# A change to a kernel

A Trainium2 kernel in raw Bass. Each change is traced through the code before it is run; then its result is given, and at the end why.

## The inputs

From the reference program:

~~~python
D_MODEL = 1024
BATCH = 1
SEQ = 1024
DEPTH = 1
MEM_LEN = 256
GROUP_WIDTH = 384
MIX_WIDTH = 4 * GROUP_WIDTH
SSD_HEAD_DIM = 64
SSD_HEADS = GROUP_WIDTH // SSD_HEAD_DIM
SSD_GROUPS = 2
SSD_STATE = 128
SSD_CONV = 4
SSD_CHUNK = 128
SSD_CONV_CH = GROUP_WIDTH + 2 * SSD_GROUPS * SSD_STATE
DT_MIN = 0.001
DT_MAX = 0.1
SC_WIDTH = 3
ATT_HEAD_DIM = 64
ATT_HEADS = 6
ATT_WIDTH = ATT_HEADS * ATT_HEAD_DIM
DILATED_PATTERNS = ((128, 1), (512, 4), (2048, 16))
CF_KERNEL = 31
IN_SIZES = (GROUP_WIDTH, SSD_CONV_CH, SSD_HEADS,
            GROUP_WIDTH, GROUP_WIDTH, GROUP_WIDTH,
            ATT_WIDTH, ATT_WIDTH, ATT_WIDTH,
            GROUP_WIDTH, GROUP_WIDTH)
N_IN = 6 * GROUP_WIDTH + SSD_CONV_CH + SSD_HEADS + 3 * ATT_WIDTH
CA_HEADS = 4
CA_HEAD_DIM = D_MODEL // CA_HEADS
N_EXPERT_GROUPS = 4
EXPERTS_PER_GROUP = 8
N_EXPERTS = N_EXPERT_GROUPS * EXPERTS_PER_GROUP
TOP_K = 2
EXPERT_HIDDEN = D_MODEL // 2
MOE_BLOCK = 256
RMS_EPS = 1e-6
LN_EPS = 1e-5
~~~

The reference program's inputs, by name, type and shape:

~~~text
x: float32 [1, 1024, 1024]
mem: float32 [1, 256, 1024]
norm_mix: float32 [1, 1024]
w_in: float32 [1, 1024, 4358]
ssd_conv_w: float32 [1, 4, 896]
ssd_conv_b: float32 [1, 896]
ssd_dt_bias: float32 [1, 6]
ssd_a_log: float32 [1, 6]
ssd_d: float32 [1, 6]
ssd_norm: float32 [1, 384]
sc_conv_w: float32 [1, 3, 384]
attn_q_norm: float32 [1, 64]
attn_k_norm: float32 [1, 64]
cf_conv_w: float32 [1, 31, 384]
cf_conv_b: float32 [1, 384]
cf_ln_g: float32 [1, 384]
cf_ln_b: float32 [1, 384]
w_out: float32 [1, 1536, 1024]
norm_ca: float32 [1, 1024]
norm_mem: float32 [1, 1024]
ca_wq: float32 [1, 1024, 1024]
ca_wkv: float32 [1, 1024, 2048]
ca_q_norm: float32 [1, 256]
ca_k_norm: float32 [1, 256]
ca_wo: float32 [1, 1024, 1024]
norm_ffn: float32 [1, 1024]
router_group_w: float32 [1, 1024, 4]
router_group_b: float32 [1, 4]
router_expert_w: float32 [1, 1024, 32]
router_expert_b: float32 [1, 32]
exp_w_gate: float32 [1, 32, 1024, 512]
exp_w_up: float32 [1, 32, 1024, 512]
exp_w_down: float32 [1, 32, 512, 1024]
~~~

## The kernel

This version passes the check below. Parts that the changes do not touch are left out, as marked.

~~~python
from collections import namedtuple
from contextlib import ExitStack
import numpy as np
import concourse.bass as bass
import concourse.mybir as mybir
from concourse.alu_op_type import AluOpType as ALU
F32 = mybir.dt.float32
I32 = mybir.dt.int32
ACT = mybir.ActivationFunctionType
LN_EXP = "natural_log_exp_and_others"
AX = mybir.AxisListType.X
ds = bass.ds
P = 128
D = 1024
SEQ = 1024
MEM = 256
KD = D // P
NT = SEQ // P
GW = 384
GT = GW // P
HEADS = 6
# ... lines 22 to 24 left out
CF_K, SSD_K, SC_K = 31, 4, 3
CA_H, CA_D = 4, 256
NG, EPG = 4, 8
NE = NG * EPG
EH = 512
RMS_EPS, LN_EPS = 1e-6, 1e-5
BIG = 1.0e30
TOK_COLS = 4 * GW + HEADS
NFEAT = 3 * XBC_T + 1
# ... lines 34 to 36 left out
PC = {}
# ... lines 38 to 41 left out
    PC[_n] = _at
# ... lines 43 to 55 left out
AT_QT, AT_KT, AT_V, AT_Z, AT_DT = 10240, 13312, 16384, 19456, 22528
AT_B = 22592
ARENA = 53100
# ... lines 59 to 64 left out
def cut(ap, t):
    return ap[:, ds(t, 1), :].rearrange("p o n -> p (o n)")
# ... lines 67 to 83 left out
def phase_tokens(nc, e):
    A = e.A
    HT = A(AT_HT, KD, SEQ)
    QT, KT = A(AT_QT, GT, SEQ), A(AT_KT, GT, SEQ)
    V, Z, DT = A(AT_V, NT, GW), A(AT_Z, NT, GW), A(AT_DT, NT, HEADS)
    at = AT_B
    W = A(at, KD, TOK_COLS); at += KD * TOK_COLS
    X = [A(at + D * p, D) for p in (0, 1)]; at += 2 * D
    H = [A(at + D * p, D) for p in (0, 1)]; at += 2 * D
    HC = [A(at + D * p, KD, P) for p in (0, 1)]; at += 2 * D
    Y = [A(at + 1536 * p, 1536) for p in (0, 1)]; at += 3072
    SQ = A(at, 2 * GW); at += 2 * GW
    junk = A(at, D); at += D
    TB = A(at, 1024); at += 1024
# ... lines 98 to 105 stand in the diff
    PQK = e.pair(3)
    PP = [e.PS[:, 2 + n, :] for n in range(3)]
    PDT = e.PS[:, 5, 0:HEADS]
    half = NT // 2
    with nc.Block() as block:
        @block.sync
        def _(sp):
            sp.dma_start(e.arena[:, AT_CONST:AT_PAR], e.d.consts).then_inc(S.const_ld, 16)
            sp.dma_start(e.par, e.d.par).then_inc(S.par_ld, 16)
# ... lines 115 to 126 stand in the diff
            sp.wait_ge(S.tab_st, 32)
        @block.gpsimd
        def _(g):
            tb = TB.bitcast(I32).rearrange("p (r c) -> p r c", c=4)
            g.memset(ZROW[0:1, :], 0.0).then_inc(S.tab_init, 1)
            g.memset(TB.bitcast(I32), 0).then_inc(S.tab_init, 1)
            g.wait_ge(S.tab_init, 2)
            g.memset(tb[:, :, 0:1], SEQ).then_inc(S.tab_init, 1)
            g.memset(tb[:, :, 1:2], SKIP).then_inc(S.tab_init, 1)
            prime(g, S.ht_copied)
            with g.Fori(0, half) as i:
                for p in (0, 1):
                    t = 2 * i + p
                    g.wait_ge(S.hT_ready, done(t))
                    g.tensor_copy(HT[:, :, ds(t * P, P)], HC[p]).then_inc(S.ht_copied, 1)
        @block.scalar
        def _(act):
# ... lines 144 to 148 left out
            def body(i, p, last):
                t = 2 * i + p
                if not last:
                    rms(1 - p, 16 * i + 16 * (p + 1))
                act.wait_ge(S.qk_psum, done(t - 2))
                for n in range(3):
                    act.wait_ge(S.proj_psum, done(t, 3, n))
                    act.activation(Y[p][:, 512 * n:512 * n + 512], PP[n], ACT.Copy).then_inc(S.y_ready, 1)
                act.drain()
                act.wait_ge(S.qss_ready, done(t))
                rstd(act, qr, qss, HD, e.eps_rms).then_inc(S.qr_ready, 1)
                act.activation(cut(Z, t), Y[p][:, 3 * GW:4 * GW], ACT.Copy)
                act.activation(cut(V, t), Y[p][:, 2 * GW:3 * GW], ACT.Copy)
                act.drain()
            act.preload_act_table_set(LN_EXP)
            prime(act, S.r_ready, (S.y_ready, 3), S.qr_ready)
            act.wait_ge(S.row_ld, 16)
# ... lines 166 to 170 left out
            body(half - 1, 1, True)
        @block.tensor
        def _(pe):
            def transposes(p, t):
                pe.wait_ge(S.h_ready, done(t))
                pe.wait_ge(S.hT_ready, done(t - 1))
# ... lines 177 to 186 stand in the diff
                    ins.then_inc(S.proj_psum, 1)
                pe.wait_ge(S.dt_done, done(t - 1))
                for k in range(KD):
                    ins = pe.matmul(PDT, HC[p][:, k, :], W[:, k, 4 * GW:TOK_COLS], start=k == 0, stop=k == KD - 1)
                ins.then_inc(S.dt_psum, 1)
                if not last:
                    transposes(1 - p, t + 1)
                pe.wait_ge(S.qn_ready, done(t))
                pe.wait_ge(S.qk_done, done(t - 1))
                for k in range(2 * GT):
                    ins = pe.transpose(PQK[:, k * P:(k + 1) * P], Y[p][:, k * P:(k + 1) * P], e.ident)
                ins.then_inc(S.qk_psum, 1)
# ... lines 199 to 206 stand in the diff
            body(half - 1, 1, True)
        @block.vector
        def _(v):
            def scale_h(p, t):
                v.wait_ge(S.r_ready, done(t))
                v.wait_ge(S.T_psum, done(t - 2))
                v.tensor_scalar(H[p], X[p], rs[:, p:p + 1], None, ALU.mult).then_inc(S.h_ready, 1)
            def evac_h(p, t):
                v.wait_ge(S.T_psum, done(t))
                v.wait_ge(S.ht_copied, done(t - 2))
                v.wait_ge(S.dt_psum, done(t - 2))
                v.tensor_tensor(HC[p], PH.rearrange("p (k n) -> p k n", n=P),
                                bc(e.pcol("g_mix", KD).unsqueeze(2), [P, KD, P]), ALU.mult).then_inc(S.hT_ready, 1)
            def body(i, p, last):
                t = 2 * i + p
                if not last:
                    scale_h(1 - p, t + 1)
                v.wait_ge(S.y_ready, done(t, 3, 1))
                v.tensor_tensor(SQ, Y[p][:, 0:2 * GW], Y[p][:, 0:2 * GW], ALU.mult)
                v.drain()
                v.tensor_reduce(qss, SQ.rearrange("p (h n) -> p h n", n=HD), AX, ALU.add).then_inc(S.qss_ready, 1)
                v.wait_ge(S.qr_ready, done(t))
                newton(v, qr, qss, qt, HD)
                yq = Y[p][:, 0:2 * GW].rearrange("p (h n) -> p h n", n=HD)
                v.tensor_tensor(yq, yq, bc(qr.unsqueeze(2), [P, 12, HD]), ALU.mult).then_inc(S.qn_ready, 1)
                if not last:
                    evac_h(1 - p, t + 1)
                v.wait_ge(S.dt_psum, done(t))
                v.tensor_tensor(cut(DT, t), PDT, e.rowp("dt_b", HEADS), ALU.add).then_inc(S.dt_done, 1)
                v.wait_ge(S.qk_psum, done(t))
                for n, (T, g) in enumerate(((QT, "att_q"), (KT, "att_k"))):
                    ins = v.tensor_scalar(T[:, :, ds(t * P, P)], PQK[:, n * GW:(n + 1) * GW].rearrange("p (k n) -> p k n", n=P),
                                          e.pcol(g, 1), None, ALU.mult)
                ins.then_inc(S.qk_done, 1)
                v.drain()
# ... lines 242 to 253 left out
            body(half - 1, 1, True)
def phase_features(nc, e):
    A = e.A
    HT, Z = A(AT_HT, KD, SEQ), A(AT_Z, NT, GW)
    at = AT_B
# ... lines 259 to 282 stand in the diff
                for j in range(3):
                    load(2 * GT + 3 * c + j, j)
            with sp.Fori(0, XBC_T // 2) as i:
                for j in range(2):
                    load(5 * GT + 2 * i + j, j)
            load(NFEAT - 1, 0)
        @block.gpsimd
        def _(g):
# ... lines 291 to 295 left out
            g.sem_inc(S.pads, 1)
# ... lines 297 to 317 left out
        def _(act):
# ... lines 319 to 334 left out
            def xbc(m, i, j):
                act.wait_ge(S.acc_ready, done(m - 2))
                evac(5 * GT + m, j, XR[j][:, SSP:SSP + SEQ])
                act.wait_ge(S.acc_ready, done(m))
                act.activation(cut(XBC, m) if not isinstance(m, int) else XBC[:, m, :], AC[j], ACT.Silu).then_inc(S.silu_done, 1)
# ... lines 340 to 346 left out
        def _(v):
            def taps(out, src, w, K):
                for k in range(1, K):
                    v.drain()
# ... lines 351 to 377 stand in the diff
                v.tensor_scalar(AC[j], XR[j][:, 0:SEQ], col("ssd_w", m * SSD_K), col("ssd_b", m), ALU.mult, ALU.add)
                taps(AC[j], lambda k: XR[j][:, k:k + SEQ], lambda k: col("ssd_w", m * SSD_K + k), SSD_K).then_inc(S.acc_ready, 1)
                v.drain()
            with v.Fori(0, XBC_T // 2) as i:
# ... lines 382 to 384 left out
def phase_ssd(nc, e):
    A = e.A
# ... lines 387 to 389 left out
    at = e.at_XBC + XBC_T * SEQ
# ... lines 391 to 398 left out
    Y = A(at, HEADS, HD); at += GW
# ... lines 400 to 408 left out
    S = e.sems("ssd", "dt_abs dt_exp dt_one dt_ln a_exp da_ready xc_ready tr_psum xb_ready rd_ready cb_psum cb_read d_psum d_exp "
               "cs_exp mt_ready xdt_ready xdd_ready y_psum yo_psum st_psum y_read st_ready ss_ready r_ready yn_ready yT_psum yT_done")
# ... lines 411 to 550 left out
def phase_attention(nc, e):
    A = e.A
    QT, KT, V = A(AT_QT, GT, SEQ), A(AT_KT, GT, SEQ), A(AT_V, NT, GW)
    at = e.at_XBC
# ... lines 555 to 563 left out
    S = e.sems("att", "settled qkv_ready s_psum m_ready p_ready t_psum pt_ready o_psum o_read")
# ... lines 565 to 569 left out
    with nc.Block() as block:
# ... lines 571 to 649 left out
        def _(act):
# ... lines 651 to 659 left out
            def copy_out(j, s):
# ... lines 661 to 664 left out
                act.wait_ge(S.o_psum, done(g - 2))
# ... lines 666 to 673 left out
def phase_norm_cf(nc, e):
    A = e.A
    U2 = A(e.at_U2, GT, SEQ)
# ... lines 677 to 692 stand in the diff
        @block.tensor
        def _(pe):
            for h in range(2):
                for k in range(GT):
                    ins = pe.matmul(e.PS[:, h, :], e.ones, U2[:, k, 512 * h:512 * h + 512], start=k == 0, stop=k == GT - 1)
# ... lines 698 to 722 left out
        def _(act):
            for t in range(NT):
                act.wait_ge(S.at_psum, t + 1)
                act.activation(AT_T[:, :, t * P:(t + 1) * P], e.PS[:, 4 + t % 4, 0:GW].rearrange("p (k n) -> p k n", n=P), ACT.Copy).then_inc(S.at_done, 1)
            act.wait_ge(S.var_psum, 1)
            rstd(act, R, e.pair(1), GW, e.eps_ln).then_inc(S.r_ready, 1)
# ... lines 729 to 732 left out
def phase_out(nc, e):
    A = e.A
# ... lines 735 to 753 stand in the diff
                    sp.wait_ge(S.x1_ready, done(t - 2))
                    sp.dma_start(XI[p], e.d.x[ds(t * P, P), :]).then_inc(x_ld[p], 16)
        @block.gpsimd
        def _(g):
            prime(g, (S.cc_ready, len(CAT)))
            with g.Fori(0, NT // 2) as i:
                for p in (0, 1):
                    t = 2 * i + p
                    g.wait_ge(S.o_psum, done(t - 2))
                    for n, c in enumerate(CAT):
                        g.tensor_copy(CC[p][:, n * GT:(n + 1) * GT, :], c[:, :, ds(t * P, P)]).then_inc(S.cc_ready, 1)
        @block.scalar
        def _(act):
            pass
# ... lines 768 to 774 stand in the diff
                    pe.wait_ge(S.cc_ready, done(t, len(CAT)))
                    pe.wait_ge(S.x1_ready, done(t - 2))
                    for h in range(2):
                        for k in range(NC):
                            ins = pe.matmul(e.PS[:, 2 * p + h, :], CC[p][:, k, :], W[:, k, 512 * h:512 * h + 512], start=k == 0, stop=k == NC - 1)
                    ins.then_inc(S.o_psum, 1)
        @block.vector
        def _(v):
            prime(v, S.x1_ready)
            with v.Fori(0, NT // 2) as i:
                for p in (0, 1):
                    t = 2 * i + p
                    v.wait_ge(S.o_psum, done(t))
                    v.wait_ge(x_ld[p], 16 * i + 16)
                    v.tensor_tensor(cut(X1, t), e.pair(p), XI[p], ALU.add).then_inc(S.x1_ready, 1)
# ... lines 790 to 823 stand in the diff
            rstd(act, rs, ss, D, e.eps_rms).then_inc(S.r_ready, 1)
            for n in range(4):
                for m in range(2):
                    act.wait_ge(S.kv_psum, 2 * n + m + 1)
                    out = K[m][:, 512 * n:512 * n + 512] if n < 2 else VM[:, m, 512 * (n - 2):512 * (n - 1)]
                    act.activation(out, e.PS[:, 4 + (2 * n + m) % 2, :], ACT.Copy).then_inc(S.kv_out, 1)
            for m in range(2):
                act.wait_ge(S.kss_ready, m + 1)
                rstd(act, kr[m], ks[m], CA_D, e.eps_rms).then_inc(S.kr_ready, 1)
        @block.tensor
        def _(pe):
            for m in range(2):
                pe.wait_ge(S.h_ready, m + 1)
# ... lines 837 to 854 left out
        def _(v):
# ... lines 856 to 863 left out
            for m in range(2):
# ... lines 865 to 867 left out
                v.tensor_reduce(ks[m], H[m].rearrange("p (h n) -> p h n", n=CA_D), AX, ALU.add).then_inc(S.kss_ready, 1)
                v.wait_ge(S.kr_ready, m + 1)
                newton(v, kr[m], ks[m], kt, CA_D)
                kh = K[m].rearrange("p (h n) -> p h n", n=CA_D)
                v.tensor_tensor(kh, kh, bc(kr[m].unsqueeze(2), [P, CA_H, CA_D]), ALU.mult).then_inc(S.kn_ready, 1)
            for m in range(2):
                v.wait_ge(S.kT_psum, m + 1)
                for q in range(2):
                    v.tensor_scalar(KM.rearrange("p (h q) m -> p q h m", q=2)[:, q, :, m * P:(m + 1) * P],
                                    e.pair(m).rearrange("p (h q n) -> p q h n", q=2, n=P)[:, q], e.pcol("ca_k", 2)[:, q:q + 1], None, ALU.mult)
def phase_cross(nc, e):
# ... lines 879 to 888 stand in the diff
    SQ = A(at, D); at += D
# ... lines 890 to 895 left out
    RT = A(at, KD, P); at += D
# ... lines 897 to 904 stand in the diff
    heads = lambda ap: ap.rearrange("p (h n) -> p h n", n=CA_D)
    T_, Q_, S_, W_ = e.pair(0), e.pair(1), e.pair(2), e.pair(3)
    def steps(eng, start, body):
        start()
        with eng.Fori(0, NT // 2 - 1) as i:
# ... lines 910 to 912 left out
        body(NT - 1, 1, NT // 2 - 1, False, False)
# ... lines 914 to 924 stand in the diff
                    sp.wait_ge(S.h3_ready, done(t))
                    sp.dma_start(e.d.h3[ds(t * P, P), :], H3[p]).then_inc(h3_st[p], 16)
# ... lines 927 to 932 left out
        def _(act):
            def norm_h(t):
                act.wait_ge(S.h_ready, done(t - 1))
                act.sem_inc(S.settled, 1)
# ... lines 937 to 939 left out
            def q_out(t, h):
# ... lines 941 to 945 left out
            def exp(t):
# ... lines 947 to 957 left out
            def body(t, p, i, nxt, nxt2):
                act.wait_ge(S.pT_psum, done(t))
                act.activation(PT.rearrange("p k n -> p (k n)"), W_, ACT.Copy).then_inc(S.pT_ready, 1)
                if nxt:
                    act.wait_ge(S.qT_psum, done(t))
                    q_out(t + 1, 0)
                act.wait_ge(S.oT_psum, done(t))
                act.activation(OT.rearrange("p k n -> p (k n)"), T_, ACT.Copy).then_inc(S.oT_ready, 1)
                if nxt:
                    q_out(t + 1, 1)
                    q_norm(t + 1)
                if nxt2:
                    norm_h(t + 2)
                act.wait_ge(S.x_ready, done(t))
                act.sem_inc(S.settled, 1)
                act.activation(junk, cut(X1, t) if not isinstance(t, int) else X1[:, t, :], ACT.Square, accum_out=ss3)
                act.drain()
                rstd(act, rs3, ss3, D, e.eps_rms).then_inc(S.r3_ready, 1)
                if nxt:
                    exp(t + 1)
            steps(act, start, body)
        @block.tensor
        def _(pe):
# ... lines 981 to 992 left out
            def q_transposed(t):
                pe.wait_ge(S.qn_ready, done(t))
                pe.wait_ge(S.oT_ready, done(t - 1))
                transposes(T_, Q, S.qT_psum)
            def scores(t):
                pe.wait_ge(S.qT_ready, done(t))
# ... lines 999 to 1004 left out
            def start():
# ... lines 1006 to 1019 stand in the diff
                transposes(W_, PR, S.pT_psum)
                if nxt:
                    pe.wait_ge(S.hT_ready, done(t + 1))
                    project(Q_, HT, WQ, 0).then_inc(S.qa_psum, 1)
# ... lines 1024 to 1029 left out
                ins.then_inc(S.o_psum, 1)
# ... lines 1031 to 1060 left out
        def _(v):
# ... lines 1062 to 1109 left out
            def body(t, p, i, nxt, nxt2):
# ... lines 1111 to 1137 left out
                v.tensor_tensor(LG[:, t, :] if isinstance(t, int) else cut(LG, t), S_[:, 0:NG + NE], e.rowp("r_b", NG + NE), ALU.add).then_inc(S.lg_done, 1)
                v.drain()
            steps(v, start, body)
def phase_route(nc, e):
# ... lines 1142 to 1147 stand in the diff
        r = A(at, *s)
        at += n
        return r
    EL, OH1, OH2, AS, CUM, T = (new(NT, NE) for _ in range(6))
    OG, EG, TG = new(NT, NG), new(NT, NG), new(NT, NG)
# ... lines 1153 to 1155 left out
    CNT, CNI, NO, CO, TO, OL = new(NE), new(NE), new(NE), new(NE), new(NE, MAX_OVER + 1), new(4, MAX_OVER + 1)
    rowi, sloti = ROW.bitcast(I32), SLOT.bitcast(I32)
# ... lines 1158 to 1167 stand in the diff
                g.iota(rowi[:, k, :, 0:1], pattern=[[P, NT], [0, 1]], base=0, channel_multiplier=1)
                g.iota(rowi[:, k, :, 1:2], pattern=[[P, NT], [0, 1]], base=k * SEQ, channel_multiplier=1)
# ... lines 1170 to 1175 left out
            for k in range(2):
                for t in range(NT):
                    g.indirect_dma_start(out=e.d.tab, out_offset=bass.IndirectOffsetOnAxis(ap=sloti[:, k, t:t + 1], axis=0),
                                         in_=rowi[:, k, t, :], in_offset=None).then_inc(S.tab_st, 16)
            g.wait_ge(S.tab_st, 16 * 2 * NT)
# ... lines 1181 to 1195 left out
        def _(v):
# ... lines 1197 to 1203 left out
            def first(onehot, x, best, n, ranks, tmp):
# ... lines 1205 to 1285 left out
            v.tensor_scalar(N, N, float(NE * SEQ - P), None, ALU.min)
            v.drain()
            v.tensor_copy(OV.bitcast(I32)[:, 0, :], OV[:, 3, :])
            v.tensor_copy(OV.bitcast(I32)[:, 1, :], N)
            v.tensor_copy(OV.bitcast(I32)[:, 2, 0:1], CO[:, NE - 1:NE])
# ... lines 1291 to 1301 stand in the diff
    HT = [A(at + EH * p, EH // P, P) for p in (0, 1)]; at += 2 * EH
    Y = [A(at + D * p, D) for p in (0, 1)]; at += 2 * D
    assert at <= ARENA, at
    at = AT_HT
    XG = [A(at + D * p, D) for p in (0, 1)]; at += 2 * D
    IX = A(at, NE, 4); at += NE * 4
    IG = [A(at + 4 * p, 4) for p in (0, 1)]; at += 8
    IS = [A(at + 4 * p, 4) for p in (0, 1)]; at += 8
# ... lines 1310 to 1318 stand in the diff
    PGU = [(e.PS[:, 2 + 2 * p, :], e.PS[:, 3 + 2 * p, :]) for p in (0, 1)]
    last = NE // 2 - 1
# ... lines 1321 to 1328 left out
    with nc.Block() as block:
        @block.sync
        def _(sp):
            w = lambda src, x, n: src[ds(x, 1)].rearrange("o p (k n) -> p (o k) n", n=n)
            def load(x, p):
                sp.dma_start(W[p][0], w(e.d.w_gate, x, EH)).then_inc(wg_ld[p], 16)
# ... lines 1335 to 1343 stand in the diff
                    sp.wait_ge(S.gu_psum, done(x - 2))
                    load(x, p)
                    sp.wait_ge(S.y_psum, done(x - 2))
                    load_down(x, p)
        @block.gpsimd
        def _(g):
            def gather(x, p):
                g.wait_ge(S.xT_psum, done(x - 2))
                g.tensor_copy(IGI[p], IXI[:, ds(x, 1), :].rearrange("p o n -> p (o n)")).then_inc(S.ig_ready, 1)
                g.wait_ge(S.ig_ready, x + 1)
                g.sem_inc(S.settled, 1)
# ... lines 1355 to 1462 left out
    e.exp = dict(W=W[0], XT=XT[0], E=E_, HID=HID[0], HT=HT[0], Y=Y[0], XG=XG[0], IX=IX[:, 0, :])
def phase_overflow(nc, e):
    A = e.A
    b = e.exp
    W, XT, E_, HID, HT, Y, XG, IX = (b[k] for k in ("W", "XT", "E", "HID", "HT", "Y", "XG", "IX"))
# ... lines 1468 to 1470 left out
    S = e.sems("over", "settled w_ld ix_ld xg_ld y_st xT_psum xT_ready gu_psum g_silu hid_ready hT_psum hT_ready y_psum y_out")
# ... lines 1472 to 1480 left out
            def body(n):
                x = sp.value_load(OV[0:1, 0, ds(n, 1)], min_val=0, max_val=NE - 1)
                sp.wait_ge(S.y_out, n + 1)
                for m, (src, w) in enumerate(((e.d.w_gate, EH), (e.d.w_up, EH), (e.d.w_down, D))):
                    sp.dma_start(W[m], src[ds(x, 1)].rearrange("o p (k n) -> p (o k) n", n=w)).then_inc(S.w_ld, 16)
# ... lines 1486 to 1488 left out
            def body(n):
                row = g.value_load(OV[0:1, 1, ds(n, 1)], min_val=0, max_val=NE * SEQ - P)
                g.wait_ge(S.y_out, n + 1)
                g.dma_start(IX.bitcast(I32), e.d.tab[ds(row, P), :]).then_inc(S.ix_ld, 16)
                g.wait_ge(S.ix_ld, 16 * n + 16)
                g.sem_inc(S.settled, 1)
                g.indirect_dma_start(out=XG, out_offset=None, in_=e.d.h3,
                                     in_offset=bass.IndirectOffsetOnAxis(ap=IX.bitcast(I32)[:, 0:1], axis=0)).then_inc(S.xg_ld, 16)
                g.wait_ge(S.y_out, n + 2)
                g.sem_inc(S.settled, 1)
                g.indirect_dma_start(out=e.d.yc, out_offset=bass.IndirectOffsetOnAxis(ap=IX.bitcast(I32)[:, 1:2], axis=0), in_=Y,
                                     in_offset=None, bounds_check=2 * SEQ - 1, oob_is_err=False).then_inc(S.y_st, 16)
                g.wait_ge(S.y_st, 16 * n + 16)
                g.sem_inc(S.settled, 1)
# ... lines 1503 to 1505 left out
            def body(n):
                act.wait_ge(S.gu_psum, n + 1)
                act.activation(E_, G, ACT.Silu).then_inc(S.g_silu, 1)
                act.wait_ge(S.hT_psum, n + 1)
                act.activation(HT.rearrange("p k n -> p (k n)"), PH, ACT.Copy).then_inc(S.hT_ready, 1)
                act.wait_ge(S.y_psum, n + 1)
                act.activation(Y, PY, ACT.Copy, scale=IX[:, 2:3]).then_inc(S.y_out, 1)
# ... lines 1513 to 1516 left out
            def body(n):
                pe.wait_ge(S.xg_ld, 16 * n + 16)
                for k in range(KD):
                    ins = pe.transpose(PX[:, k * P:(k + 1) * P], XG[:, k * P:(k + 1) * P], e.ident)
                ins.then_inc(S.xT_psum, 1)
                pe.wait_ge(S.xT_ready, n + 1)
                pe.wait_ge(S.w_ld, 48 * n + 48)
                for m, out in enumerate((G, U)):
                    for k in range(KD):
                        ins = pe.matmul(out, XT[:, k, :], W[m][:, k, :], start=k == 0, stop=k == KD - 1)
                ins.then_inc(S.gu_psum, 1)
                pe.wait_ge(S.hid_ready, n + 1)
                for k in range(EH // P):
                    ins = pe.transpose(PH[:, k * P:(k + 1) * P], HID[:, k * P:(k + 1) * P], e.ident)
                ins.then_inc(S.hT_psum, 1)
                pe.wait_ge(S.hT_ready, n + 1)
                for h in range(2):
                    for k in range(EH // P):
                        ins = pe.matmul(PY[:, 512 * h:512 * h + 512], HT[:, k, :], W[2][:, k, 512 * h:512 * h + 512], start=k == 0, stop=k == EH // P - 1)
                ins.then_inc(S.y_psum, 1)
# ... lines 1537 to 1539 left out
            def body(n):
                v.wait_ge(S.xT_psum, n + 1)
                v.tensor_tensor(XT, PX.rearrange("p (k n) -> p k n", n=P), bc(e.pcol("g_ffn", KD).unsqueeze(2), [P, KD, P]), ALU.mult).then_inc(S.xT_ready, 1)
                v.wait_ge(S.g_silu, n + 1)
                v.tensor_tensor(HID, E_, U, ALU.mult).then_inc(S.hid_ready, 1)
            loop(v, body)
def phase_final(nc, e):
    A = e.A
    X1 = A(e.at_X1, NT, D)
    at = e.at_ca
    YC = [A(at + 2 * D * p, 2, D) for p in (0, 1)]; at += 4 * D
    O = [A(at + D * p, D) for p in (0, 1)]
    S = e.sems("fin", "y_ld0 y_ld1 added out_st0 out_st1")
# ... lines 1553 to 1581 left out
            def body(t, p, loads):
                v.wait_ge(y_ld[p], loads)
                v.tensor_tensor(O[p], cut(X1, t), YC[p][:, 0, :], ALU.add)
                v.drain()
                v.tensor_tensor(O[p], O[p], YC[p][:, 1, :], ALU.add).then_inc(S.added, 1)
# ... lines 1587 to 1592 left out
def build(nc, d):
# ... lines 1594 to 1596 left out
    with ctx:
        e.arena = ctx.enter_context(nc.sbuf_tensor("arena", [P, ARENA], F32))
        e.PS = ctx.enter_context(nc.psum_tensor("psum", [P, 8, 512], F32))
        def A(at, *shape):
            n = int(np.prod(shape))
            ap = e.arena[:, at:at + n]
            if len(shape) == 2:
                ap = ap.rearrange("p (a b) -> p a b", a=shape[0])
            elif len(shape) == 3:
                ap = ap.rearrange("p (a b c) -> p a b c", a=shape[0], b=shape[1])
            return ap
        def sems(phase, names):
            s = namedtuple(phase, names)(*[nc.alloc_semaphore(f"{phase}_{n}") for n in names.split()])
            e.used += list(s)
            return s
        e.A, e.sems = A, sems
# ... lines 1613 to 1615 left out
        e.par, e.row = A(AT_PAR, NPAR), A(AT_ROW, NROW)
# ... lines 1617 to 1621 left out
        e.at_XBC = e.at_YSC + GT * SEQ
        e.at_CAT_SSD, e.at_CAT_ATT, e.at_CAT_CF = AT_HT, AT_HT + GT * SEQ, AT_B
        e.CAT = [A(a, GT, SEQ) for a in (e.at_CAT_SSD, e.at_YSC, e.at_CAT_ATT, e.at_CAT_CF)]
        e.at_X1 = AT_QT
        e.at_work_out = e.at_XBC + NT * GW + 12 * D
        e.at_KM, e.at_VM = AT_HT, AT_HT + KD * MEM
        e.at_LG = e.at_VM + 2 * D
        e.at_over = e.at_LG + NT * (NG + NE)
# ... lines 1630 to 1636 stand in the diff
            phase(nc, e)
PHASES = [phase_tokens, phase_features, phase_ssd, phase_attention, phase_norm_cf, phase_out, phase_memory, phase_cross,
          phase_route, phase_experts, phase_overflow, phase_final]
# ... lines 1640 to 1647 left out
def kernel(**a):
# ... lines 1649 to 1651 left out
    cols = lambda v: v.reshape(-1, P).T
# ... lines 1653 to 1655 left out
    z, xbc, dt, sb, sc, sh, q, k, v, ca, cg = (w_in[:, o[n]:o[n + 1]] for n in range(11))
    w_tok = np.concatenate([q, k, v, z, dt], axis=1).reshape(KD, P, TOK_COLS).transpose(1, 0, 2)
# ... lines 1658 to 1660 left out
    w_feat = np.stack(feats).reshape(NFEAT, KD, P, P).transpose(0, 2, 1, 3).reshape(NFEAT, P, KD * P)
    taps = lambda w: w.reshape(w.shape[0], -1, P).transpose(2, 1, 0).reshape(P, -1)
    twice = lambda g: np.concatenate([g, g]).reshape(P, 1)
    par = np.concatenate([cols(f["norm_mix"][0]), cols(f["norm_ca"][0]), cols(f["norm_mem"][0]), cols(f["norm_ffn"][0]),
# ... lines 1665 to 1670 left out
    arrays = dict(x=f["x"][0], mem=f["mem"][0], consts=constants(), par=par, row=row, w_tok=w_tok, w_feat=w_feat,
                  w_out=f["w_out"][0], ca_wq=f["ca_wq"][0], ca_wkv=f["ca_wkv"][0], ca_wo=f["ca_wo"][0],
                  wg=f["router_group_w"][0], we=f["router_expert_w"][0],
                  w_gate=rows(f["exp_w_gate"][0]), w_up=rows(f["exp_w_up"][0]), w_down=rows(f["exp_w_down"][0]))
# ... lines 1675 to 1685 left out
~~~

## The check

Each version is built for the chip and then run in the instruction-level simulator with its race detector on. The run must end, and the outputs must be finite and agree with the reference within bounds. A version can fail by a data race, a semaphore race, a deadlock, NaN or inf, wrong values, a read of memory that it has not written, or a refusal by the build. The simulator fills memory that was never written with NaN and refuses most reads of bytes that still belong to an earlier tile.

## Change 1, to the kernel above

~~~diff
--- before.py
+++ after.py
@@ -98,8 +98,10 @@
     ZROW = A(at, 1024); at += 1024
     ss, rs = A(at, 2), A(at + 2, 2)
     qss, qr, qt = A(at + 4, 12), A(at + 16, 12), A(at + 28, 12)
-    assert at + 64 <= ARENA
-    S = e.sems("tok", "const_ld par_ld row_ld w_ld x_ld0 x_ld1 tab_init tab_st r_ready h_ready T_psum hT_ready ht_copied "
+    e.W_feat = [A(ARENA - D * (j + 1), KD, P) for j in range(3)]
+    e.feat_ld = e.sems("feat_ld", "w_ld0 w_ld1 w_ld2")
+    assert at + 64 <= ARENA - 3 * D
+    S = e.sems("tok", "const_ld par_ld row_ld w_ld0 w_ld1 w_ld2 x_ld0 x_ld1 tab_init tab_st r_ready h_ready T_psum hT_ready ht_copied "
                "proj_psum dt_psum y_ready qss_ready qr_ready qn_ready qk_psum qk_done dt_done")
     x_ld = [S.x_ld0, S.x_ld1]
     PH = e.pair(0)
@@ -115,12 +117,16 @@
             sp.dma_start(e.row, e.d.row.partition_broadcast(P)).then_inc(S.row_ld, 16)
             for p in (0, 1):
                 sp.dma_start(X[p], e.d.x[p * P:(p + 1) * P, :]).then_inc(x_ld[p], 16)
-            sp.dma_start(W, e.d.w_tok).then_inc(S.w_ld, 16)
+            for n in range(3):
+                cols = slice(512 * n, 512 * n + 512 if n < 2 else TOK_COLS)
+                sp.dma_start(W[:, :, cols], e.d.w_tok[:, :, cols]).then_inc((S.w_ld0, S.w_ld1, S.w_ld2)[n], 16)
             with sp.Fori(1, half) as i:
                 for p in (0, 1):
                     t = 2 * i + p
                     sp.wait_ge(S.h_ready, done(t - 2))
                     sp.dma_start(X[p], e.d.x[ds(t * P, P), :]).then_inc(x_ld[p], 16)
+            for j in range(2):
+                sp.dma_start(e.W_feat[j].rearrange("p k n -> p (k n)"), e.d.w_feat[j]).then_inc(e.feat_ld[j], 16)
             sp.wait_ge(S.tab_init, 4)
             sp.dma_start(e.d.tab.rearrange("(p r) c -> p (r c)", p=P), TB.bitcast(I32)).then_inc(S.tab_st, 16)
             sp.dma_start(e.d.h3[SEQ:SEQ + 1, :], ZROW[0:1, :]).then_inc(S.tab_st, 16)
@@ -177,10 +183,12 @@
                 for k in range(KD):
                     ins = pe.transpose(PH[:, k * P:(k + 1) * P], H[p][:, k * P:(k + 1) * P], e.ident)
                 ins.then_inc(S.T_psum, 1)
-            def body(i, p, last):
+            def body(i, p, last, first=False):
                 t = 2 * i + p
                 pe.wait_ge(S.hT_ready, done(t))
                 for n in range(3):
+                    if first:
+                        pe.wait_ge((S.w_ld0, S.w_ld1, S.w_ld2)[n], 16)
                     pe.wait_ge(S.y_ready, done(t - 1, 3, n))
                     for k in range(KD):
                         ins = pe.matmul(PP[n], HC[p][:, k, :], W[:, k, 512 * n:512 * n + 512], start=k == 0, stop=k == KD - 1)
@@ -199,8 +207,9 @@
             prime(pe, S.T_psum, (S.proj_psum, 3), S.dt_psum, S.qk_psum)
             pe.wait_ge(S.const_ld, 16)
             transposes(0, 0)
-            pe.wait_ge(S.w_ld, 16)
-            with pe.Fori(0, half - 1) as i:
+            body(0, 0, False, True)
+            body(0, 1, False)
+            with pe.Fori(1, half - 1) as i:
                 body(i, 0, False)
                 body(i, 1, False)
             body(half - 1, 0, False)
@@ -259,24 +268,24 @@
     UP = A(at, GT, SEQ + 32); at += GT * (SEQ + 32)
     U2 = A(e.at_U2, GT, SEQ); YSC = A(e.at_YSC, GT, SEQ); XBC = A(e.at_XBC, XBC_T, SEQ)
     at = e.at_XBC + XBC_T * SEQ
-    W = [A(at + D * j, KD, P) for j in range(3)]; at += 3 * D
+    W = e.W_feat
     EG = A(at, SEQ); at += SEQ
     AS = A(at, SEQ); at += SEQ
     SP_ = A(at, SEQ + 4); at += SEQ + 4
     XR = [A(at + (SEQ + 4) * p, SEQ + 4) for p in (0, 1)]; at += 2 * (SEQ + 4)
     AC = [A(at + SEQ * p, SEQ) for p in (0, 1)]; at += 2 * SEQ
-    assert at <= ARENA, at
+    assert at <= ARENA - 3 * D, at
     SCC, SCH, SCT = EG, AS, AC[0]
     CFP, SCP, SSP = CF_K - 1, SC_K - 1, SSD_K - 1
-    S = e.sems("feat", "w_ld0 w_ld1 w_ld2 pads f_psum f_evac u_ready sc_done acc_ready silu_done")
-    w_ld = [S.w_ld0, S.w_ld1, S.w_ld2]
+    S = e.sems("feat", "pads f_psum f_evac u_ready sc_done acc_ready silu_done")
+    w_ld = e.feat_ld
     with nc.Block() as block:
         @block.sync
         def _(sp):
             def load(n, j):
                 sp.wait_ge(S.f_psum, n + 1)
                 sp.dma_start(W[j].rearrange("p k n -> p (k n)"), e.d.w_feat[ds(n, 1)].rearrange("o p n -> p (o n)")).then_inc(w_ld[j], 16)
-            with sp.Fori(0, GT) as c:
+            with sp.Fori(1, GT) as c:
                 for j in range(2):
                     load(2 * c + j, j)
             with sp.Fori(0, GT) as c:
@@ -351,27 +360,35 @@
                     ins = v.scalar_tensor_tensor(out, src(k), w(k), out, ALU.mult, ALU.add)
                 return ins
             def col(name, at):
-                o = PC[name]
-                return e.par[:, ds(o + at, 1)] if not isinstance(at, int) else e.par[:, o + at:o + at + 1]
+                return e.par[:, ds(PC[name] + at, 1)]
             prime(v, S.u_ready, S.sc_done, S.acc_ready)
             v.wait_ge(S.pads, 1)
-            with v.Fori(0, GT) as c:
+            def gate(c):
                 v.wait_ge(S.f_evac, 2 * c + 4)
                 v.tensor_tensor(UP[:, ds(c, 1), CFP:CFP + SEQ].rearrange("p o n -> p (o n)"), AS, EG, ALU.mult).then_inc(S.u_ready, 1)
                 v.drain()
-            with v.Fori(0, GT) as c:
-                v.wait_ge(S.f_evac, 2 * GT + 3 * c + 5)
-                v.tensor_tensor(SP_[:, SCP:SCP + SEQ], SCC, SCH, ALU.mult)
-                v.drain()
-                v.tensor_scalar(SCT, SP_[:, 0:SEQ], col("sc_w", c * SC_K), None, ALU.mult)
-                taps(SCT, lambda k: SP_[:, k:k + SEQ], lambda k: col("sc_w", c * SC_K + k), SC_K)
-                v.drain()
-                v.tensor_tensor(cut(YSC, c), cut(YSC, c), SCT, ALU.mult).then_inc(S.sc_done, 1)
-                v.drain()
+            def conv_cf(c):
                 u = lambda k: UP[:, ds(c, 1), k:k + SEQ].rearrange("p o n -> p (o n)")
                 v.tensor_scalar(cut(U2, c), u(0), col("cf_w", c * CF_K), col("cf_b", c), ALU.mult, ALU.add)
                 taps(cut(U2, c), u, lambda k: col("cf_w", c * CF_K + k), CF_K)
                 v.drain()
+            gate(0)
+            with v.Fori(1, GT) as c:
+                gate(c)
+                conv_cf(c - 1)
+            def short(c):
+                v.wait_ge(S.f_evac, 2 * GT + 3 * c + 5)
+                v.tensor_tensor(SP_[:, SCP:SCP + SEQ], SCC, SCH, ALU.mult)
+                v.drain()
+                v.tensor_scalar(SCT, SP_[:, 0:SEQ], col("sc_w", c * SC_K), None, ALU.mult)
+                taps(SCT, lambda k: SP_[:, k:k + SEQ], lambda k: col("sc_w", c * SC_K + k), SC_K)
+                v.drain()
+                v.tensor_tensor(cut(YSC, c), cut(YSC, c), SCT, ALU.mult).then_inc(S.sc_done, 1)
+                v.drain()
+            short(0)
+            conv_cf(GT - 1)
+            with v.Fori(1, GT) as c:
+                short(c)
             def xbc(m, j):
                 v.wait_ge(S.f_evac, 5 * GT + m + 3)
                 v.wait_ge(S.silu_done, done(m - 2))
@@ -677,16 +694,21 @@
     CF = A(e.at_CAT_CF, GT, SEQ)
     AT_T = A(e.at_CAT_ATT, GT, SEQ)
     ATT = e.ATT
-    at = e.at_XBC + NT * GW
+    at = AT_QT
     XC = A(at, GT, SEQ); at += GT * SEQ
     SQ = A(at, GT, SEQ); at += GT * SEQ
     R = A(at, SEQ); at += SEQ
-    assert at <= ARENA
+    assert at <= AT_Z
+    e.W_out = A(e.at_XBC + NT * GW, len(e.CAT) * GT, D)
+    e.XI = [A(e.at_work_out + D * p, D) for p in (0, 1)]
+    e.out_ld = e.sems("out_ld", "w_ld x_ld0 x_ld1")
     S = e.sems("cf", "mu_psum xc_ready sq_ready var_psum r_ready n_ready at_psum at_done")
     with nc.Block() as block:
         @block.sync
         def _(sp):
-            pass
+            sp.dma_start(e.W_out, e.d.w_out.rearrange("(k p) n -> p k n", p=P)).then_inc(e.out_ld.w_ld, 16)
+            for p in (0, 1):
+                sp.dma_start(e.XI[p], e.d.x[p * P:(p + 1) * P, :]).then_inc((e.out_ld.x_ld0, e.out_ld.x_ld1)[p], 16)
         @block.gpsimd
         def _(g):
             pass
@@ -735,19 +757,18 @@
     X1 = A(e.at_X1, NT, D)
     CAT = e.CAT
     NC = len(CAT) * GT
-    at = e.at_XBC + NT * GW
-    W = A(at, NC, D); at += NC * D
-    assert at <= ARENA, at
-    XI = [A(e.at_work_out + D * p, D) for p in (0, 1)]
+    W, XI = e.W_out, e.XI
     CC = [A(e.at_work_out + 2 * D + NC * P * p, NC, P) for p in (0, 1)]
-    S = e.sems("out", "w_ld x_ld0 x_ld1 cc_ready o_psum x1_ready")
-    x_ld = [S.x_ld0, S.x_ld1]
+    S = e.sems("out", "cc_ready o_psum x1_ready")
+    x_ld = [e.out_ld.x_ld0, e.out_ld.x_ld1]
+    e.W_mem, e.X_mem = A(e.at_ca, KD, 512), [A(e.at_X1 - 2 * D + D * p, D) for p in (0, 1)]
+    e.mem_ld = e.sems("mem_ld", "x_ld w_ld0")
     with nc.Block() as block:
         @block.sync
         def _(sp):
             for p in (0, 1):
-                sp.dma_start(XI[p], e.d.x[p * P:(p + 1) * P, :]).then_inc(x_ld[p], 16)
-            sp.dma_start(W, e.d.w_out.rearrange("(k p) n -> p k n", p=P)).then_inc(S.w_ld, 16)
+                sp.dma_start(e.X_mem[p], e.d.mem[p * P:(p + 1) * P, :]).then_inc(e.mem_ld.x_ld, 16)
+            sp.dma_start(e.W_mem, e.d.ca_wkv.rearrange("(k p) n -> p k n", p=P)[:, :, 0:512]).then_inc(e.mem_ld.w_ld0, 16)
             with sp.Fori(1, NT // 2) as i:
                 for p in (0, 1):
                     t = 2 * i + p
@@ -768,7 +789,7 @@
         @block.tensor
         def _(pe):
             prime(pe, S.o_psum)
-            pe.wait_ge(S.w_ld, 16)
+            pe.wait_ge(e.out_ld.w_ld, 16)
             with pe.Fori(0, NT // 2) as i:
                 for p in (0, 1):
                     t = 2 * i + p
@@ -790,34 +811,40 @@
 def phase_memory(nc, e):
     A = e.A
     KM, VM = A(e.at_KM, KD, MEM), A(e.at_VM, 2, D)
+    at = ARENA - KD * (2 * D + NG + NE)
+    e.ca = A(at, KD, D), A(at + KD * D, KD, D), A(at + 2 * KD * D, KD, NG + NE)
+    WQ, WO, WR = e.ca
+    e.end_ca = at
     at = e.at_ca
-    W = [A(at + 4096 * p, KD, 512) for p in (0, 1)]; at += 8192
-    X = [A(at + D * p, D) for p in (0, 1)]; at += 2 * D
+    W, X = [e.W_mem, A(at + 4096, KD, 512)], e.X_mem; at += 8192
     H = [A(at + D * p, D) for p in (0, 1)]; at += 2 * D
     MT = A(at, KD, MEM); at += KD * MEM
     K = [A(at + D * p, D) for p in (0, 1)]; at += 2 * D
     SQ = A(at, D); at += D
     ss, rs = A(at, 2), A(at + 2, 2)
     ks, kr, kt = [A(at + 4 + 12 * p, 4) for p in (0, 1)], [A(at + 8 + 12 * p, 4) for p in (0, 1)], A(at + 28, 4)
-    assert at + 32 <= ARENA
-    S = e.sems("mem", "x_ld w_ld0 w_ld1 r_ready h_ready T_psum mT_ready kv_psum kv_out kss_ready kr_ready kn_ready kT_psum kT_done")
-    w_ld = [S.w_ld0, S.w_ld1]
+    assert at + 32 <= e.end_ca
+    S = e.sems("mem", "w_ld1 r_ready h_ready T_psum mT_ready kv_psum kv_out kss_ready kr_ready kn_ready kT_psum kT_done")
+    w_ld = [e.mem_ld.w_ld0, S.w_ld1]
+    e.ca_ld = e.sems("ca_ld", "wq_ld wo_ld wr_ld")
     with nc.Block() as block:
         @block.sync
         def _(sp):
-            for p in (0, 1):
-                sp.dma_start(X[p], e.d.mem[p * P:(p + 1) * P, :]).then_inc(S.x_ld, 16)
-            for n in range(4):
+            for n in range(1, 4):
                 if n >= 2:
                     sp.wait_ge(S.kv_psum, 2 * (n - 2) + 2)
                 sp.dma_start(W[n % 2], e.d.ca_wkv.rearrange("(k p) n -> p k n", p=P)[:, :, 512 * n:512 * n + 512]).then_inc(w_ld[n % 2], 16)
         @block.gpsimd
         def _(g):
-            pass
+            g.dma_start(WR[:, :, 0:NG], e.d.wg.rearrange("(k p) n -> p k n", p=P)).then_inc(e.ca_ld.wr_ld, 16)
+            g.dma_start(WR[:, :, NG:], e.d.we.rearrange("(k p) n -> p k n", p=P)).then_inc(e.ca_ld.wr_ld, 16)
+            g.wait_ge(w_ld[1], 16)
+            g.dma_start(WQ, e.d.ca_wq.rearrange("(k p) n -> p k n", p=P)).then_inc(e.ca_ld.wq_ld, 16)
+            g.dma_start(WO, e.d.ca_wo.rearrange("(k p) n -> p k n", p=P)).then_inc(e.ca_ld.wo_ld, 16)
         @block.scalar
         def _(act):
             act.preload_act_table_set(LN_EXP)
-            act.wait_ge(S.x_ld, 32)
+            act.wait_ge(e.mem_ld.x_ld, 32)
             for p in (0, 1):
                 act.activation(SQ, X[p], ACT.Square, accum_out=ss[:, p:p + 1])
                 act.drain()
@@ -879,10 +906,8 @@
     A = e.A
     X1, KM, VM = A(e.at_X1, NT, D), A(e.at_KM, KD, MEM), A(e.at_VM, 2, D)
     LG = A(e.at_LG, NT, NG + NE)
+    WQ, WO, WR = e.ca
     at = e.at_ca
-    WQ = A(at, KD, D); at += KD * D
-    WO = A(at, KD, D); at += KD * D
-    WR = A(at, KD, NG + NE); at += KD * (NG + NE)
     H = A(at, D); at += D
     HT = A(at, KD, P); at += D
     Q = A(at, D); at += D
@@ -897,8 +922,8 @@
     junk = A(at, D); at += D
     ss, rs, ss3, rs3 = A(at, 1), A(at + 1, 1), A(at + 2, 1), A(at + 3, 1)
     qs, qr, qt, mx, den = (A(at + 4 + 4 * n, 4) for n in range(5))
-    assert at + 32 <= ARENA, at
-    S = e.sems("ca", "settled wq_ld wo_ld wr_ld r_ready h_ready hT_psum hT_ready qa_psum q_psum q_out qss_ready qr_ready qn_ready qT_psum qT_ready "
+    assert at + 32 <= e.end_ca, at
+    S = e.sems("ca", "settled r_ready h_ready hT_psum hT_ready qa_psum q_psum q_out qss_ready qr_ready qn_ready qT_psum qT_ready "
                "s_psum sm_ready p_ready den_ready pT_psum pT_ready o_psum on_ready oT_psum oT_ready wo_psum x_ready r3_ready h3_ready "
                "h3T_psum h3T_ready lg_psum lg_done h3_st0 h3_st1")
     h3_st = [S.h3_st0, S.h3_st1]
@@ -914,11 +939,6 @@
     with nc.Block() as block:
         @block.sync
         def _(sp):
-            for h in range(2):
-                sp.dma_start(WQ[:, :, 512 * h:512 * h + 512], e.d.ca_wq.rearrange("(k p) n -> p k n", p=P)[:, :, 512 * h:512 * h + 512]).then_inc(S.wq_ld, 16)
-            sp.dma_start(WO, e.d.ca_wo.rearrange("(k p) n -> p k n", p=P)).then_inc(S.wo_ld, 16)
-            sp.dma_start(WR[:, :, 0:NG], e.d.wg.rearrange("(k p) n -> p k n", p=P)).then_inc(S.wr_ld, 16)
-            sp.dma_start(WR[:, :, NG:], e.d.we.rearrange("(k p) n -> p k n", p=P)).then_inc(S.wr_ld, 16)
             with sp.Fori(0, NT // 2) as i:
                 for p in (0, 1):
                     t = 2 * i + p
@@ -1006,14 +1026,14 @@
                 prime(pe, S.hT_psum, S.qa_psum, S.q_psum, S.qT_psum, S.s_psum, S.pT_psum, S.o_psum, S.oT_psum, S.wo_psum, S.h3T_psum, S.lg_psum)
                 h_transposed(0)
                 pe.wait_ge(S.hT_ready, done(0))
-                pe.wait_ge(S.wq_ld, 32)
+                pe.wait_ge(e.ca_ld.wq_ld, 16)
                 project(Q_, HT, WQ, 0).then_inc(S.qa_psum, 1)
                 project(Q_, HT, WQ, 1).then_inc(S.q_psum, 1)
                 q_transposed(0)
                 h_transposed(1)
                 scores(0)
-                pe.wait_ge(S.wo_ld, 16)
-                pe.wait_ge(S.wr_ld, 32)
+                pe.wait_ge(e.ca_ld.wo_ld, 16)
+                pe.wait_ge(e.ca_ld.wr_ld, 32)
             def body(t, p, i, nxt, nxt2):
                 pe.wait_ge(S.p_ready, done(t))
                 pe.wait_ge(S.x_ready, done(t - 1))
@@ -1142,6 +1162,12 @@
     A = e.A
     LG = A(e.at_LG, NT, NG + NE)
     at = e.at_ca
+    e.W_exp = []
+    for p in (0, 1):
+        e.W_exp.append((A(at, KD, EH), A(at + 4096, KD, EH), A(at + 8192, EH // P, D)))
+        at += 12288
+    e.at_exp = at
+    e.exp_ld = e.sems("exp_ld", "wg_ld0 wg_ld1 wu_ld0 wu_ld1 wd_ld0 wd_ld1")
     def new(*s):
         nonlocal at
         n = int(np.prod(s))
@@ -1158,10 +1184,15 @@
     PG, PN = e.PS[:, 0, 0:NT * NE], e.PS[:, 1, 0:NE]
     S = e.sems("route", "iota_done g_ready g_exp e_ready e_exp a_ready pos_psum row_ready tab_st cnt_psum")
     OV = A(e.at_over, 4, MAX_OVER + 1)
+    assert at <= ARENA
     with nc.Block() as block:
         @block.sync
         def _(sp):
-            pass
+            for p in (0, 1):
+                for n, (src, ld) in enumerate(((e.d.w_gate, (e.exp_ld.wg_ld0, e.exp_ld.wg_ld1)), (e.d.w_up, (e.exp_ld.wu_ld0, e.exp_ld.wu_ld1)),
+                                               (e.d.w_down, (e.exp_ld.wd_ld0, e.exp_ld.wd_ld1)))):
+                    w = e.W_exp[p][n]
+                    sp.dma_start(w, src[p:p + 1].rearrange("o p (k n) -> p (o k) n", n=w.shape[2])).then_inc(ld[p], 16)
         @block.gpsimd
         def _(g):
             for k in range(2):
@@ -1291,11 +1322,7 @@
             v.drain()
 def phase_experts(nc, e):
     A = e.A
-    at = e.at_ca
-    W = []
-    for p in (0, 1):
-        W.append((A(at, KD, EH), A(at + 4096, KD, EH), A(at + 8192, EH // P, D)))
-        at += 12288
+    W, at = e.W_exp, e.at_exp
     XT = [A(at + D * p, KD, P) for p in (0, 1)]; at += 2 * D
     E_ = A(at, EH); at += EH
     HID = [A(at + EH * p, EH) for p in (0, 1)]; at += 2 * EH
@@ -1310,9 +1337,9 @@
     assert at <= e.at_X1
     IXI = IX.bitcast(I32)
     IGI, ISI = [a.bitcast(I32) for a in IG], [a.bitcast(I32) for a in IS]
-    S = e.sems("exp", "settled ig_ready is_ready ix_ld wg_ld0 wg_ld1 wu_ld0 wu_ld1 wd_ld0 wd_ld1 xg_ld0 xg_ld1 y_st0 y_st1 xT_psum xT_ready gu_psum g_silu gu_read "
+    S = e.sems("exp", "settled ig_ready is_ready ix_ld xg_ld0 xg_ld1 y_st0 y_st1 xT_psum xT_ready gu_psum g_silu gu_read "
                "hT_psum hT_ready y_psum y_out")
-    wg_ld, wu_ld, wd_ld = (S.wg_ld0, S.wg_ld1), (S.wu_ld0, S.wu_ld1), (S.wd_ld0, S.wd_ld1)
+    wg_ld, wu_ld, wd_ld = e.exp_ld[0:2], e.exp_ld[2:4], e.exp_ld[4:6]
     xg_ld, y_st = (S.xg_ld0, S.xg_ld1), (S.y_st0, S.y_st1)
     PX, PY = e.pair(0), e.pair(3)
     PH = e.PS[:, 0, :]
@@ -1335,9 +1362,6 @@
                 sp.dma_start(W[p][1], w(e.d.w_up, x, EH)).then_inc(wu_ld[p], 16)
             def load_down(x, p):
                 sp.dma_start(W[p][2], w(e.d.w_down, x, D)).then_inc(wd_ld[p], 16)
-            for p in (0, 1):
-                load(p, p)
-                load_down(p, p)
             with sp.Fori(1, NE // 2) as i:
                 for p in (0, 1):
                     x = 2 * i + p
@@ -1630,7 +1654,7 @@
         e.at_ca = e.at_X1 + NT * D
         e.used = []
         for phase in PHASES:
-            if phase == phase_experts:
+            if phase == phase_route:
                 nc.clear_and_free_semaphores(e.used)
                 nc.all_engine_barrier()
                 e.used = []
~~~

### Trace

1. Hunks in order.
 - Tokens: `e.W_feat` (three 1024-float slots at the arena's end), sems `feat_ld`, `w_ld` split in three.
 - Tokens sync: three column loads of `W`, and two early `w_feat` loads.
 - Tokens PE: `first` waits, trip 0 peeled, `Fori(1, half - 1)`.
 - Features: `W`, sems, sync starting at 1; vector reordered into `gate`, `conv_cf`, `short`.
 - Norm_cf: `XC`, `SQ`, `R` move to `AT_QT`; `W_out` and `XI` load early.
 - Out: early `X_mem`, `W_mem`.
 - Memory: `e.ca` at the arena's end, loaded by gpsimd; one sync load gone.
 - Cross: weights come from `e.ca`, waits change.
 - Route: `W_exp` carved and loaded, scratch moved behind it.
 - Experts: first loads removed.
 - Build: the semaphore clear moves from before experts to before route.

2. Token space. From 22592: `W` 12336 gives 34928, X/H/HC 41072, Y 44144, SQ 44912, junk 45936, TB 46960, ZROW 47984, plus 64 is 48048. The limit is 53100 - 3072 = 50028. The slots start at 52076, 51052 and 50028, so nothing in this phase overlaps the early loads.

3. Does any projection read columns before they land? Pieces are 0:512, 512:1024 and 1024:1542. For t=0 the PE waits the matching semaphore before group n. `PDT` uses columns 1536:1542, in piece 2, already waited. Later tiles follow on the PE queue. The peel gives i=0 by hand, i=1,2 in the loop, i=3 at the end: eight tiles, same order of `transposes`. Integer arguments to `done` occur already in `body(half - 1, ...)`.

4. Feature weights. Loads 0 and 1 go to slots 0 and 1 with `feat_ld`; the loop now starts at c=1, n=2, waiting `f_psum` 3. The vector's `2 * c + 4` for two evacuations implies counts primed by 2, so 3 means feature 0 is finished and slot 0 free. At n=6 the wait is 7, feature 4 in slot 0 finished. Increments per slot are unchanged in number, so the unseen PE waits keep their meaning. No clear lies between these phases.

5. Feature scratch. `UP` is 3 * 1056, ending at 25760. Lines that fix `at_U2` are left out, but the old layout held three further 1024 slots below the same limit. Removing them from the middle and reserving them at the end costs exactly the same, so the assertion is equivalent to the old one.

6. Vector order in features. `gate(0)`; c=1: `gate(1)`, `conv_cf(0)`; c=2: `gate(2)`, `conv_cf(1)`; then `short(0)`, `conv_cf(2)`, `short(1)`, `short(2)`. Does each convolution read a finished `UP` row? `gate` ends in `v.drain()`, and row c-1 was gated a trip earlier; pads are waited once before. The Vector page warns that consecutive ops are not a safe read-after-write; here a drain stands in front of every tap and after every function. `SCT` is `AC[0]`, touched only by `short` until `xbc`, which follows a drain.

7. Could that order deadlock? `gate(2)` waits `f_evac` 8, six features; the scalar engine may need `u_ready` from `gate(1)`, already issued. `short(0)` waits 11, nine features, after all three gates. `conv_cf` waits on nothing. The scalar lines are left out, but `u_ready` still follows its gate's read of `EG`/`AS` and `sc_done` its `short`, in the same relative sequence. `ds` with a plain int in `col` matches `cut(Z, t)` with an int t in the tokens tail.

8. Norm_cf. `XC`, `SQ`, `R` take 10240 to 17408, below 19456, over attention's Q, K, V, whose reader was the previous block. `CAT_ATT` ends at `AT_HT` + 6144; with `HT` 8192 long before 10240 that is at most 8192. `W_out` covers `at_XBC`+3072 through +15360, and `XI` starts there at `at_work_out`. Old `XC`/`SQ`/`R` occupied this range and are gone; `ATT` is below it, as the old start `e.at_XBC + NT * GW` shows. `CF` and `U2` lie below `at_XBC`.

9. Out. `W_out` is waited with 16, `x_ld[p]` with 16*i+16; the first 16 comes from norm_cf, the reload at i=1 waits `x1_ready`. `X_mem` is 8192..10240: beyond `CAT_ATT`, before `X1`. `W_mem` is 18432..22528: `X1` ends at 18432 and `CAT_CF` begins at 22592. Both are free during the matmuls.

10. Memory. `end_ca` is 53100 - 8 * 2084 = 36428. Locals: 26624, H 28672, MT 30720, K 32768, SQ 33792, plus 32 = 33824, within it. Weight block 0 comes from `mem_ld.w_ld0`; n=1 goes to 22528, n=2 waits `kv_psum` 2, n=3 waits 4. `x_ld` still reaches 32 before the scalar reads.

11. The gpsimd wait `w_ld[1]` of 16: can n=3's increments meet it falsely? n=3 issues only after the n=1 matmuls, and those need the first 16, so partial counts never mix. `WR` (52812..53100), `WQ` (36428..) and `WO` (44620..) touch no memory local; the out phase's `W`, `XI` and `CC` (to `at_work_out` + 5120) were its own. The loads are plain copies with no cast, legal on that queue. `WQ` is 1024 rows of 4 KiB.

12. Cross. Locals lose 16672 floats in front and stop 16672 earlier, so the assertion is again equivalent. `wq_ld` gets one DMA, so 16; `wr_ld` two, so 32; `wo_ld` one. The waits in `start` match, on the PE.

13. Route. `W_exp` takes 18432..43008. Does its load overwrite `H3` while a store reads it? The final wait on `h3_st` would be in left-out lines. Yet experts gathers `e.d.h3`, and those semaphores are local to cross, so the store's ordering has to come from there. `LG` and `OV` sit near `AT_HT`, `X1` ends at 18432.

14. Route scratch has 10092 floats. The six [8,32] tiles are 1536, the rest are rows of 32 and small tables; `MAX_OVER` is not printed, but nothing near that size appears, and the assertion guards it.

15. Clear. `exp_ld` is allocated inside `phase_route`, after the moved clear, so its counts survive to experts. Semaphores cleared belong to tokens through cross; `ca_ld`, `mem_ld`, `out_ld` and `feat_ld` were all waited to full counts by then. Without the later clear, route through final uses about 52 semaphores; the first span about 135, under the 256 on the core, of which some are reserved.

16. Experts. `e.exp_ld[0:2]`, `[2:4]`, `[4:6]` match the name order. Route loads expert p into slot p with the same rearrangement: `w.shape[2]` is 512, 512, 1024. The loop continues at x=2 with `gu_psum` and `y_psum` waits intact. `at_exp` = 43008 equals the old position.

17. Weighing: no fault was met. The riskiest access is the `W_exp` load over cross's scratch, closed by the block end and the `h3` ordering that experts already needs; next is the early `W_mem` load, closed by `X1` ending at 18432 and `CAT_CF` starting at 22592. The forecast is a pass, with residual doubt about the left-out scalar waits in features.

Verdict before the run: it passes the check (chance of passing: 85 in 100).

### Result

The version passed the check.

## Why change 1 passed

A near version failed with a semaphore race:

~~~text
SemaphoreRace: PE (I-313) waits for semaphore $103 tok_w_ld >= 16, which can be met by SP (I-57) (incremented it to 16) and also by SP (I-59) (incremented it to 48): on hardware the wait may pass after either.
~~~

From that version to this one (the hunks that bear on the fault; 14 others are left out):

~~~diff
--- before.py
+++ after.py
@@ -99,6 +99,8 @@
     ss, rs = A(at, 2), A(at + 2, 2)
     qss, qr, qt = A(at + 4, 12), A(at + 16, 12), A(at + 28, 12)
-    assert at + 64 <= ARENA
-    S = e.sems("tok", "const_ld par_ld row_ld w_ld x_ld0 x_ld1 tab_init tab_st r_ready h_ready T_psum hT_ready ht_copied "
+    e.W_feat = [A(ARENA - D * (j + 1), KD, P) for j in range(3)]
+    e.feat_ld = e.sems("feat_ld", "w_ld0 w_ld1 w_ld2")
+    assert at + 64 <= ARENA - 3 * D
+    S = e.sems("tok", "const_ld par_ld row_ld w_ld0 w_ld1 w_ld2 x_ld0 x_ld1 tab_init tab_st r_ready h_ready T_psum hT_ready ht_copied "
                "proj_psum dt_psum y_ready qss_ready qr_ready qn_ready qk_psum qk_done dt_done")
     x_ld = [S.x_ld0, S.x_ld1]
@@ -118,5 +120,5 @@
             for n in range(3):
                 cols = slice(512 * n, 512 * n + 512 if n < 2 else TOK_COLS)
-                sp.dma_start(W[:, :, cols], e.d.w_tok[:, :, cols]).then_inc(S.w_ld, 16)
+                sp.dma_start(W[:, :, cols], e.d.w_tok[:, :, cols]).then_inc((S.w_ld0, S.w_ld1, S.w_ld2)[n], 16)
             with sp.Fori(1, half) as i:
                 for p in (0, 1):
@@ -185,5 +189,5 @@
                 for n in range(3):
                     if first:
-                        pe.wait_ge(S.w_ld, 16 * (n + 1))
+                        pe.wait_ge((S.w_ld0, S.w_ld1, S.w_ld2)[n], 16)
                     pe.wait_ge(S.y_ready, done(t - 1, 3, n))
                     for k in range(KD):
~~~

The likeliest break was loading `W` in three column pieces on one counter. Change 1 gives each piece its own semaphore, `.then_inc((S.w_ld0, S.w_ld1, S.w_ld2)[n], 16)`, and the PE waits `pe.wait_ge((S.w_ld0, S.w_ld1, S.w_ld2)[n], 16)` before group n. Each of the three receives one DMA, so 16 can only mean that this piece has landed.

The near version put all three DMAs on `S.w_ld` and waited `16 * (n + 1)`. Its message names `tok_w_ld >= 16`, met by SP I-57 (to 16) and by SP I-59 (to 48). They are likely the n=0 and n=2 pieces. Nothing on the sync queue waits between the issues.

The rule comes from the message, and the Trainium skill's DMA page agrees. A DMA's engines finish independently, so with two DMAs in flight on one semaphore early increments of the later one can fill the earlier one's count; the page asks for one semaphore per in-flight slot. The first projection could then multiply columns not yet loaded. The kernel before the change used one DMA and one wait of 16. No run on the chip is shown.

The trace in hindsight. Step 3 decided it, "the PE waits the matching semaphore before group n", but as data coverage; it never said why one shared count would fail. Step 11 applied that reasoning only to `w_ld[1]`.

Step 1 is false: "one sync load gone" in memory. Three are: two `X` loads and the n=0 weight load.

The sums 48048, 36428, 135 and 52 semaphores recount. Step 4's PE side of `f_psum`, step 7's scalar waits, step 8's place of `U2`, step 11's claim that the n=1 matmuls need the first 16, step 13's final `h3_st` wait, step 14's sizes and `MAX_OVER`, and step 15's full waits on `feat_ld` and on `mem_ld.w_ld0` rested on left-out lines. The pass settles those doubts for the simulator.

To carry over. When one load is split into several DMAs in flight together, check that each wait for a single piece has its own semaphore, or that every increment the wait does not count is ordered after the wait or after the increments it counted; a shared counter is also sound for a wait on the full total.
